# A change to a kernel

A Trainium2 kernel in raw Bass for eight cores. Each change is traced through the code before it is run; then its result is given, and at the end why.

## The inputs

From the reference program:

~~~python
D_MODEL = 2048
BATCH = 2
SEQ = 4096
DEPTH = 1
DEC_BATCH = 8
DEC_SEQ = 64
PAST_LEN = 4096
N_HEADS = 8
HEAD_DIM = 128
ATTN_W = N_HEADS * HEAD_DIM
CONV_CH = D_MODEL - ATTN_W
CONV_WIDTH = 3
IN_COLS = 3 * ATTN_W + 3 * CONV_CH
D_FF = ((8 * D_MODEL + 3 * 256 - 1) // (3 * 256)) * 256
QBLOCK = 128
EPS = 1e-6
def setup_inputs(seed: int = 0) -> dict:
    key = jax.random.key(seed)
    ks = jax.random.split(key, 20)
    f32 = jnp.float32
    nrm = lambda k, shape, s: jax.random.normal(k, shape, f32) * s
    return {
        "x_prompt": nrm(ks[0], (BATCH, SEQ, D_MODEL), 1.0),
        "x_sample": nrm(ks[1], (DEC_BATCH, DEC_SEQ, D_MODEL), 1.0),
        "cache_k": nrm(ks[2], (DEPTH, DEC_BATCH, PAST_LEN, N_HEADS, HEAD_DIM), 1.0),
        "cache_v": nrm(ks[3], (DEPTH, DEC_BATCH, PAST_LEN, N_HEADS, HEAD_DIM), 1.0),
        "state_conv": nrm(ks[4], (DEPTH, DEC_BATCH, CONV_WIDTH - 1, CONV_CH), 1.0),
        "g_norm1": 1.0 + nrm(ks[5], (DEPTH, D_MODEL), 0.01),
        "w_in": nrm(ks[6], (DEPTH, D_MODEL, IN_COLS), D_MODEL ** -0.5),
        "g_q": 1.0 + nrm(ks[7], (DEPTH, HEAD_DIM), 0.01),
        "g_k": 1.0 + nrm(ks[8], (DEPTH, HEAD_DIM), 0.01),
        "conv_w": nrm(ks[9], (DEPTH, CONV_WIDTH, CONV_CH), CONV_WIDTH ** -0.5),
        "g_attn_out": 1.0 + nrm(ks[10], (DEPTH, ATTN_W), 0.01),
        "g_conv_out": 1.0 + nrm(ks[11], (DEPTH, CONV_CH), 0.01),
        "w_out": nrm(ks[12], (DEPTH, D_MODEL, D_MODEL), D_MODEL ** -0.5),
        "g_norm2": 1.0 + nrm(ks[13], (DEPTH, D_MODEL), 0.01),
        "w_gate": nrm(ks[14], (DEPTH, D_MODEL, D_FF), D_MODEL ** -0.5),
        "w_up": nrm(ks[15], (DEPTH, D_MODEL, D_FF), D_MODEL ** -0.5),
        "w_down": nrm(ks[16], (DEPTH, D_FF, D_MODEL), D_FF ** -0.5),
    }
~~~

## The kernel

This version passes the check below. Parts that the changes do not touch are left out, as marked.

~~~python
import contextlib
import numpy as np
import ml_dtypes
import concourse.bass as bass
import concourse.mybir as mybir
from concourse.bass_utils import run_bass_kernel_spmd
F32 = mybir.dt.float32
BF = mybir.dt.bfloat16
AF = mybir.ActivationFunctionType
ALU = mybir.AluOpType
EPS = 1e-6
NEG = -30000.0
D = 2048
DFF = 5632
NOWN = 1088
NCV = 8 * 130 + 64
class Chain:
    def __init__(self, eng, sem):
        self.eng, self.sem, self.n = eng, sem, 0
    def step(self, ins):
        self.n += 1
        ins.then_inc(self.sem, 1)
    def settle(self):
        if self.n:
            self.eng.wait_ge(self.sem, self.n)
def build():
# ... lines 27 to 44 left out
    w_in_v = d["w_in"].rearrange("(kc p) n -> p kc n", p=128)
    with contextlib.ExitStack() as es:
        uid = [0]
        def sem(name, stack=None):
            uid[0] += 1
            return (stack or es).enter_context(nc.semaphore(f"{name}_{uid[0]}"))
        def sb(name, shape, dt, stack=None):
            uid[0] += 1
            return (stack or es).enter_context(nc.sbuf_tensor(f"{name}_{uid[0]}", list(shape), dt))
        def ps(name, shape, dt, stack):
            uid[0] += 1
            return stack.enter_context(nc.psum_tensor(f"{name}_{uid[0]}", list(shape), dt))
        identb = sb("identb", [128, 128], BF); negTb = sb("negTb", [128, 128], BF); negUb = sb("negUb", [128, 128], BF)
        maskpb = sb("maskpb", [128, 256], BF); masksb = sb("masksb", [128, 1024], BF); onesb = sb("onesbs", [128, 1], BF)
        gaT = sb("gaTs", [128, 8], F32); gcT = sb("gcTs", [128, 8], F32)
        cwT = sb("cwTs", [128, 24], F32); scT = sb("scTs", [128, 16], F32)
        gqs = sb("gqs", [128, 128], F32); gkb = sb("gkb", [128, 128], F32)
        ssq_a = sb("ssq_a", [128, 9], F32); ssq_c = sb("ssq_c", [128, 9], F32)
        ra = sb("ra", [128, 9], F32); rc = sb("rc", [128, 9], F32)
        lna = sb("lna", [128, 9], F32); lnc = sb("lnc", [128, 9], F32)
        def tr(pe, out, in_):
            return pe.transpose(out=out, in_=in_, identity=identb[:in_.shape[0], :in_.shape[0]])
        s_c = sem("c0")
# ... lines 68 to 70 left out
        with nc.Block() as blk:
            @blk.sync
            def _(sp):
                for nm, t in consts:
                    sp.dma_start(out=t[:], in_=d[nm][:, :]).then_inc(s_c, 16)
                sp.wait_ge(s_c, 16 * len(consts))
            @blk.vector
            def _(dve):
                dve.wait_ge(s_c, 16 * len(consts))
                dve.tensor_scalar(out=gqs[:], in0=gqs[:], scalar1=float(128.0 ** -0.5), scalar2=None, op0=ALU.mult)
        mblocks = [(m, 128) for m in range(8)] + [(8, 64)]
# ... lines 82 to 108 stand in the diff
        hnT = [sb(f"hnT{i}", [128, 16, 128], BF, es) for i in range(2)]
        hblk = [sb(f"hblk{i}", [128, 16, 130], BF, es) for i in range(2)]
        ss = [sb(f"ss{i}", [128, 1], F32, es) for i in range(2)]
# ... lines 112 to 120 left out
        kst = [sb(f"kTst{i}", [128, 8, 256], BF, es) for i in range(2)]
        vst = [sb(f"vst{i}", [128, 8, 2, 128], BF, es) for i in range(2)]
# ... lines 123 to 127 left out
        SMP = 32
# ... lines 129 to 141 left out
        s_x = [sem("xa"), sem("xb")]
# ... lines 143 to 148 left out
        use_of, release = {}, []
# ... lines 150 to 170 left out
        with nc.Block() as blk:
            @blk.sync
            def _(sp):
# ... lines 174 to 178 left out
                def store(bi):
# ... lines 180 to 191 left out
                    if bi < SMP and i2 == 1:
                        P = bi // 2
# ... lines 194 to 306 left out
            def _(dve):
# ... lines 308 to 323 left out
                def norm_half(bi, kind, o, dst, hf, r0, r1, g):
                    i2 = bi % 2
                    use = use_of[bi, kind]
                    for h in range(4):
                        c = hf * 512 + h * 128
                        ins = dve.scalar_tensor_tensor(out=dst[r0:r1, c:c + 128], in0=pKV[use % 4][r0:r1, h * 128:(h + 1) * 128],
# ... lines 330 to 362 left out
            def _(pe):
# ... lines 364 to 383 left out
                for bi in range(NB):
# ... lines 385 to 407 left out
                    if queries(bi):
                        pe.wait_ge(s_kn, kn_of[bi, "q1"])
                        if q_of[bi] >= 1:
                            pe.wait_ge(s_qT, q_of[bi])
# ... lines 412 to 438 stand in the diff
                top = 8 * s + 7
                for P in range(top, -1, -1):
                    c0 = max(0, P // 2 - 4 * s) * 128
                    units.append(dict(seq=len(seqs), first=P == top, last=P == 0, c0=c0, P=P, h=h, s=s,
                                      mask=P // 2 >= 4 * s and P % 2 == 1))
                seqs.append((h, s))
        first_smp = len(units)
        for P in range(16, -1, -1):
            units.append(dict(seq=len(seqs), first=P == 16, last=P == 0, c0=0, P=P, h=None, s=2, mask=False))
        seqs.append((None, 2))
        NU, NS = len(units), len(seqs)
# ... lines 450 to 461 stand in the diff
                for h in range(8):
                    b = h % 2
                    if h >= 2:
                        sp.wait_ge(s_O, last_of[2 * (h - 2) + 1] + 1)
                    for hf in range(2):
                        sp.dma_start(out=kTh[b][:, hf * 2048:(hf + 1) * 2048],
# ... lines 468 to 501 stand in the diff
                    else:
                        for hh in range(8):
                            ins = pool.tensor_scalar(out=mixA[:, hh, 1024:1088], in0=o32[b][:, hh * 64:(hh + 1) * 64],
                                                     scalar1=gaT[:, hh:hh + 1], scalar2=None, op0=ALU.mult)
                        ins.then_inc(s_mx, 1)
                    pool.wait_ge(s_sq, sq + 1)
# ... lines 508 to 534 stand in the diff
                    if ui >= 2:
                        pe.wait_ge(s_E, ui - 1)
# ... lines 537 to 572 left out
                def output(ui):
# ... lines 574 to 588 left out
                    else:
                        c = c_of(P)
                        pe.wait_ge(s_cv[c % 5], 16 * (c // 5 + 1))
                        for m in range(2):
                            for hh in range(8):
# ... lines 594 to 625 stand in the diff
                        act.wait_ge(s_S, it + 1)
                        if it >= 4:
                            act.wait_ge(s_w, it - 3)
                        act.activation(out=ef[it % 4][:, 0:3:2, c0:512],
                                       in_=pS[it % 2][:, :, c0:512], func=AF.Exp).then_inc(s_E, 1)
                    if 0 <= it - 2 < NU:
                        ui = it - 2
                        c0 = units[ui]['c0']
# ... lines 634 to 636 left out
                        act.activation(out=rr[ui % 2][:, c0:512], in_=pR[:, c0:512], func=AF.Exp).then_inc(s_R, 1)
                    if 0 <= it - 1 < NU:
                        ui = it - 1
# ... lines 640 to 854 stand in the diff
                pool.memset(ssq_c[64:128, 8:9], 1.0).then_inc(s_one, 1)
                for nn in range(4):
                    if nn >= 2:
                        pool.wait_ge(s_C, (nn - 1) * NM)
                    for half in range(2):
                        pool.dma_start(out=wo[nn % 2][:, half * 8:(half + 1) * 8, :],
                                       in_=w_out_v[:, half * 8:(half + 1) * 8, nn * 512:(nn + 1) * 512]).then_inc(s_wo[nn % 2], 16)
            @blk.scalar
            def _(act):
                ch = Chain(act, s_as)
                act.wait_ge(s_one, 2)
                for src, ln, dst in ((ssq_a, lna, ra), (ssq_c, lnc, rc)):
                    ch.step(act.activation(out=ln[:, :], in_=src[:, :], func=AF.Ln, scale=1.0 / 1024, bias=EPS))
                    ch.settle()
                    act.activation(out=dst[:, :], in_=ln[:, :], func=AF.Exp, scale=-0.5).then_inc(s_r, 1)
            @blk.tensor
            def _(pe):
                for c, (nn, m, R) in enumerate(work):
# ... lines 873 to 883 left out
                    for kc in range(8):
                        ins = pe.matmul(pC[b][:R, :], lhsT=mixC[:, kc, m * 128:m * 128 + R], rhs=wo[nn % 2][:, 8 + kc, :],
                                        start=kc == 0, stop=kc == 7)
                    ins.then_inc(s_C, 1)
            @blk.vector
            def _(dve):
                dve.wait_ge(s_r, 2)
# ... lines 891 to 896 stand in the diff
                    dve.wait_ge(s_fA, c + 1)
                    dve.wait_ge(s_C, c + 1)
                    dve.scalar_tensor_tensor(out=xs, in0=pC[b][:R, :], scalar=rc[:R, m:m + 1], in1=xs, op0=ALU.mult,
                                             op1=ALU.add).then_inc(s_fC, 1)
def stage_norm(nc, d, sb, ps, sem, tr, x1, mblocks, dstT):
    with contextlib.ExitStack() as es:
# ... lines 903 to 911 left out
        with nc.Block() as blk:
            @blk.sync
            def _(sp):
                sp.dma_start(out=gb[:], in_=d["g2bc"][:, :]).then_inc(s_g, 16)
            @blk.scalar
            def _(act):
                ch = Chain(act, s_as)
# ... lines 919 to 977 left out
        for G in range(NG + 1):
# ... lines 979 to 987 left out
                def load_w(G):
                    wi = G % 2
                    if G >= 2:
                        pool.wait_ge(s_up, (G - 1) * NGU)
                    pool.dma_start(out=wg[wi][:, :, :], in_=wgv[:, :, G * GW:(G + 1) * GW]).then_inc(s_wg[wi], 16)
                    pool.dma_start(out=wu[wi][:, :, :], in_=wuv[:, :, G * GW:(G + 1) * GW]).then_inc(s_wu[wi], 16)
# ... lines 994 to 1066 left out
            def _(sp):
                for m, R in mblocks:
                    sp.wait_ge(s_x, (NG - 1) * NDN + 4 * m + 4)
                    if m < 8:
                        sp.dma_start(out=d["y_p"][m * 128:(m + 1) * 128, :], in_=x1[:, m, :]).then_inc(s_y, 16)
                    else:
                        sp.dma_start(out=d["y_s"][:, :], in_=x1[:64, m, :]).then_inc(s_y, 16)
                sp.wait_ge(s_y, 16 * len(mblocks))
# ... lines 1075 to 1102 left out
        gaT=np.ascontiguousarray(f(g_attn_out)[0].reshape(8, 128).T),
        gcT=np.ascontiguousarray(f(g_conv_out)[0].reshape(8, 128).T),
        cwT=np.ascontiguousarray(f(conv_w)[0].reshape(3, 8, 128).transpose(2, 1, 0).reshape(128, 24)),
# ... lines 1106 to 1118 left out
    R = res.results
# ... lines 1120 to 1134 left out
~~~

## The check

Each version is built for the chip and then run in the instruction-level simulator with its race detector on. The run must end, and the outputs must be finite and agree with the reference within bounds. A version can fail by a data race, a semaphore race, a deadlock, NaN or inf, wrong values, a read of memory that it has not written, or a refusal by the build. The simulator fills memory that was never written with NaN and refuses most reads of bytes that still belong to an earlier tile. The race detector takes semaphore waits and drains, with what follows from them, as order. Queue order serves between TensorE's matmuls and transposes, except in the row-tile case below; on another engine it does not order a compute instruction's write after an earlier compute instruction's read, whatever the distance. It also counts as data races, when nothing orders them, two engines on one PSUM bank and 32-partition quadrant, reads included; two matmuls from different row tiles of one tiling mode into one bank and quadrant; and two Pool instructions in which different Q7 cores both read or both write the same 16 partitions, the cores being counted from each operand's start partition. A wait on an engine's compute instruction covers its earlier compute instructions. Most reads of SBUF or PSUM bytes last written under another tensor's name are refused, padding included.

## Change 1, to the kernel above

~~~diff
--- before.py
+++ after.py
@@ -82,27 +82,26 @@
         tiles = [(0, 512), (512, 512), (1024, 64)]
         with contextlib.ExitStack() as esM:
             mixA = sb("mixA", [128, 8, NOWN], BF, esM)
+            mixC = sb("mixC", [128, 8, NOWN], BF, esM)
             with contextlib.ExitStack() as esQ:
                 qT = sb("qTc", [128, 8, NOWN], BF, esQ)
                 knew = sb("knew", [128, 8, 128], BF, esQ)
                 vnew = sb("vnew", [128, 1024], BF, esQ)
-                stage_a(nc, d, sb, ps, sem, tr, w_in_v, mixA, qT, knew, vnew, gqs, gkb)
-                stage_attn(nc, d, sb, ps, sem, tr, qT, knew, vnew, identb, negTb, negUb, maskpb, masksb, onesb, gaT,
-                           mixA, ssq_a)
+                stage_a(nc, d, sb, ps, sem, tr, w_in_v, mixA, mixC, qT, knew, vnew, gqs, gkb)
+                stage_mix(nc, d, sb, ps, sem, tr, w_in_v, qT, knew, vnew, identb, negTb, negUb, maskpb, masksb, onesb, gaT,
+                          mixA, ssq_a, mixC, cwT, scT, gcT, ssq_c)
             with contextlib.ExitStack() as esC:
                 x1 = sb("x1", [128, 9, D], F32, esC)
-                with contextlib.ExitStack() as esC12:
-                    mixC = sb("mixC", [128, 8, NOWN], BF, esC12)
-                    stage_conv(nc, d, sb, ps, sem, w_in_v, mixC, x1, cwT, scT, gcT, onesb, ssq_c)
-                    stage_out(nc, d, sb, ps, sem, mblocks, mixA, mixC, x1, ssq_a, ssq_c, lna, lnc, ra, rc)
+                stage_out(nc, d, sb, ps, sem, mblocks, mixA, mixC, x1, ssq_a, ssq_c, lna, lnc, ra, rc)
                 h2T = sb("h2T", [128, 16, NOWN], BF, esC)
                 stage_norm(nc, d, sb, ps, sem, tr, x1, mblocks, h2T)
                 stage_ffn(nc, d, sb, ps, sem, tiles, mblocks, h2T, x1)
     return nc
-def stage_a(nc, d, sb, ps, sem, tr, w_in_v, spare, qT, knew, vnew, gqs, gkb):
+def stage_a(nc, d, sb, ps, sem, tr, w_in_v, spare0, spare1, qT, knew, vnew, gqs, gkb):
     with contextlib.ExitStack() as es:
-        w = [sb(f"wA{i}", [128, 16, 512], BF, es) for i in range(5)]
-        w.append(spare[:, :, :].rearrange("p a b -> p (a b)")[:, 0:8192].rearrange("p (k n) -> p k n", n=512))
+        w = [sb(f"wA{i}", [128, 16, 512], BF, es) for i in range(4)]
+        for t in (spare0, spare1):
+            w.append(t[:, :, :].rearrange("p a b -> p (a b)")[:, 0:8192].rearrange("p (k n) -> p k n", n=512))
         g1b = sb("g1b", [128, D], F32, es)
         xb = [sb(f"xb{i}", [128, D], F32, es) for i in range(2)]
         hn = [sb(f"hn{i}", [128, D], BF, es) for i in range(2)]
@@ -412,27 +411,37 @@
                         for h in range(8):
                             ins = tr(pe, pQT[:, h, :R], qbf[:R, h * 128:(h + 1) * 128])
                         ins.then_inc(s_trq, 1)
-def stage_attn(nc, d, sb, ps, sem, tr, qT, knew, vnew, identb, negTb, negUb, maskpb, masksb, onesb, gaT, mixA, ssq_a):
+def stage_mix(nc, d, sb, ps, sem, tr, w_in_v, qT, knew, vnew, identb, negTb, negUb, maskpb, masksb, onesb, gaT,
+              mixA, ssq_a, mixC, cwT, scT, gcT, ssq_c):
     with contextlib.ExitStack() as es:
         kTh = [sb(f"kTh{i}", [128, 4096], BF, es) for i in range(2)]
         Vh = [sb(f"Vh{i}", [128, 16, 256], BF, es) for i in range(2)]
         kst = [sb(f"kstc{i}", [128, 2, 1024], BF, es) for i in range(2)]
-        vst = [sb(f"vstc{i}", [128, 2, 1024], BF, es) for i in range(5)]
-        kTs = [sb(f"kTs{i}", [128, 16, 128], BF, es) for i in range(2)]
+        hTo = sb("hTo", [128, 16, NCV], BF, es)
+        flat = hTo[:, :, :].rearrange("p k t -> p (k t)")
+        vst = [flat[:, i * 2048:(i + 1) * 2048].rearrange("p (m n) -> p m n", m=2) for i in range(5)]
+        kTs = [flat[:, (5 + i) * 2048:(6 + i) * 2048].rearrange("p (a b) -> p a b", b=128) for i in range(2)]
+        wc = [sb(f"wc{i}", [128, 3, 16, 128], BF, es) for i in range(2)]
+        c32 = sb("c32", [128, 390], F32, es)
+        u32 = [sb(f"u32{i}", [128, 390], F32, es) for i in range(2)]
+        t1 = sb("t1", [128, 384], F32, es)
+        oc32 = [sb(f"oc32{i}", [128, 384], F32, es) for i in range(2)]
+        osqc = sb("osqc", [128, 384], F32, es)
+        cacc = sb("cacc", [128, NOWN], F32, es)
+        cpT = sb("cpT", [128, 16], F32, es); csT = sb("csT", [128, 16], F32, es)
         ef = [sb(f"ef{i}", [128, 3, 512], BF, es) for i in range(4)]
         tt = [sb(f"tt{i}", [128, 512], BF, es) for i in range(2)]
         lg = [sb(f"lg{i}", [128, 512], BF, es) for i in range(2)]
         rr = [sb(f"rr{i}", [128, 512], BF, es) for i in range(2)]
         wt = [sb(f"wt{i}", [128, 2, 512], BF, es) for i in range(3)]
         o32 = [sb(f"o32{i}", [128, 512], F32, es) for i in range(2)]
-        osq = [sb(f"osq{i}", [128, 512], F32, es) for i in range(2)]
-        oacc = sb("oacc", [128, 1152], F32, es)
-        osum = sb("osum", [128, 512], F32, es)
-        oh = sb("oh", [128, 1152], BF, es); ol = sb("ol", [128, 1152], BF, es)
+        osq = sb("osq", [128, 512], F32, es)
+        oacc = sb("oacc", [128, NOWN], F32, es)
         pS = [ps(f"pS{i}", [128, 2, 512], F32, es) for i in range(2)]
         pR = ps("pR", [128, 512], F32, es)
         pO = ps("pO", [128, 512], F32, es)
-        pC = ps("pC", [128, 16, 128], BF, es)
+        pX = [ps(f"pX{i}", [128, 512], F32, es) for i in range(2)]
+        pC = [t[:, :].bitcast(BF).rearrange("p (a b) -> p a b", b=128) for t in pX]
         units, seqs = [], []
         for h in range(8):
             for s in range(2):
@@ -450,12 +459,35 @@
         last_of = {u['seq']: ui for ui, u in enumerate(units) if u['last']}
         def c_of(P):
             return 15 - P
+        tiles = [(0, 390), (390, 390), (780, 324)]
+        work = [(g, ti) for g in range(8) for ti in range(3)]
+        order = (1, 2, 0)
+        fill, n = [0] * (NU + 3), 0
+        for it in range(first_smp - 6):
+            if it >= 18:
+                fill[it] = min({0: 8, 128: 7, 256: 6, 384: 4}[units[it]['c0']], 1152 - n)
+            if it == first_smp - 7:
+                fill[it] = 1152 - n
+            n += fill[it]
+        done, n = [], 0
+        for it in range(first_smp):
+            n += fill[it]
+            while len(done) < n // 16:
+                done.append(it)
+        at_u = [done[3 * c + 1] + 1 for c in range(24)]
+        at_o = [max(at_u[c] + 3, done[3 * c + 2] + 1) for c in range(24)]
         s_kvl = [[sem("kva0"), sem("kva1")], [sem("kvb0"), sem("kvb1")]]
         s_ck = [sem("ck0"), sem("ck1")]; s_cv = [sem(f"cv{i}") for i in range(5)]
         s_C = sem("C"); s_kTs = [sem("kTsA"), sem("kTsD")]
         s_S = sem("S"); s_E = sem("E"); s_f = sem("f"); s_T = sem("T"); s_L = sem("L"); s_tri = sem("tri"); s_R = sem("R")
         s_w = sem("w"); s_O = sem("O"); s_oc = sem("oc"); s_mx = sem("mx"); s_sq = sem("sq"); s_sum = sem("sum")
         s_hi = sem("hi"); s_M = sem("M"); s_ps = sem("ps")
+        s_h = [sem(f"hl{i}") for i in range(3)]; s_wc = [sem("wc0"), sem("wc1")]; s_G = sem("G"); s_c = sem("c32")
+        s_u = sem("u"); s_co = sem("co"); s_csq = sem("csq"); s_csum = sem("csum"); s_cs = sem("cs")
+        s_out = sem("cvo"); s_ds = sem("dsc")
+        release = []
+        for c in range(24):
+            release += [(s_c, c + 1), (s_u, c + 1), (s_co, c + 1)]
         with nc.Block() as blk:
             @blk.sync
             def _(sp):
@@ -468,34 +500,59 @@
                                      in_=d["k_keep"][h, :, hf * 2048:(hf + 1) * 2048]).then_inc(s_kvl[hf][b], 16)
                         sp.dma_start(out=Vh[b][:, hf * 8:(hf + 1) * 8, :],
                                      in_=d["v_keep"][h, :, hf * 8:(hf + 1) * 8, :]).then_inc(s_kvl[hf][b], 16)
+                    if h == 0:
+                        for ti, (T0, n) in enumerate(tiles):
+                            sp.dma_start(out=hTo[:, :, T0:T0 + n], in_=d["h_keep"][:, :, T0:T0 + n]).then_inc(s_h[ti], 16)
+                sp.wait_ge(s_cs, 16)
+                sp.dma_start(out=d["conv_pT"][:, :], in_=cpT[:, :]).then_inc(s_out, 16)
+                sp.dma_start(out=d["conv_sT"][:, :], in_=csT[:, :]).then_inc(s_out, 16)
+                sp.wait_ge(s_out, 32)
             @blk.gpsimd
             def _(pool):
                 ckv = d["ck"].rearrange("(P p m) n -> P p m n", p=128, m=2)
                 cvv = d["cv"].rearrange("(P p m) n -> P p m n", p=128, m=2)
-                def load_cache(P):
-                    c = c_of(P)
+                def load_keys(c):
                     if c >= 2:
                         pool.wait_ge(s_C, c - 1)
-                    pool.dma_start(out=kst[c % 2][:, :, :], in_=ckv[P]).then_inc(s_ck[c % 2], 16)
+                    pool.dma_start(out=kst[c % 2][:, :, :], in_=ckv[15 - c]).then_inc(s_ck[c % 2], 16)
+                def load_values(c):
                     if c >= 5:
                         pool.wait_ge(s_O, first_smp + c - 3)
-                    pool.dma_start(out=vst[c % 5][:, :, :], in_=cvv[P]).then_inc(s_cv[c % 5], 16)
-                load_cache(15)
-                load_cache(14)
-                load_cache(13)
-                pool.memset(oacc[:, 1088:1152], 0.0).then_inc(s_ps, 1)
-                for sq, (h, s) in enumerate(seqs):
+                    else:
+                        pool.wait_ge(s_G, 72)
+                    pool.dma_start(out=vst[c % 5][:, :, :], in_=cvv[15 - c]).then_inc(s_cv[c % 5], 16)
+                def load_w(g):
+                    if g >= 2:
+                        pool.wait_ge(s_G, 9 * (g - 1))
+                    for j in order:
+                        c0 = 3072 + 1024 * j + g * 128
+                        pool.dma_start(out=wc[g % 2][:, j, :, :], in_=w_in_v[:, :, c0:c0 + 128]).then_inc(s_wc[g % 2], 16)
+                def conv_out(c):
+                    g, ti = work[c]
+                    b = c % 2
+                    n = 384 if ti < 2 else 320
+                    pool.wait_ge(s_co, c + 1)
+                    if ti == 2:
+                        pool.tensor_copy(out=cpT[:, 2 * g:2 * g + 2], in_=u32[b][:, 258:260]).then_inc(s_cs, 1)
+                        pool.tensor_copy(out=csT[:, 2 * g:2 * g + 2], in_=u32[b][:, 324:326]).then_inc(s_cs, 1)
+                    if c >= 1:
+                        pool.wait_ge(s_csum, c)
+                    pool.tensor_scalar(out=mixC[:, g, ti * 384:ti * 384 + n], in0=oc32[b][:, :n], scalar1=gcT[:, g:g + 1], scalar2=None,
+                                       op0=ALU.mult)
+                    pool.tensor_tensor(out=osqc[:, :n], in0=oc32[b][:, :n], in1=oc32[b][:, :n], op=ALU.mult).then_inc(s_csq, 1)
+                    pool.wait_ge(s_csq, c + 1)
+                    acc = cacc[:, ti * 384:ti * 384 + n]
+                    if g == 0:
+                        pool.tensor_copy(out=acc, in_=osqc[:, :n]).then_inc(s_csum, 1)
+                    else:
+                        pool.tensor_tensor(out=acc, in0=acc, in1=osqc[:, :n], op=ALU.add).then_inc(s_csum, 1)
+                def attn_out(sq):
+                    h, s = seqs[sq]
                     b = sq % 2
-                    if sq == NS - 2:
-                        load_cache(12)
-                        load_cache(11)
-                    if sq == NS - 1:
-                        for P in range(10, -1, -1):
-                            load_cache(P)
                     pool.wait_ge(s_oc, sq + 1)
-                    if sq >= 2:
-                        pool.wait_ge(s_sum, sq - 1)
-                    pool.tensor_tensor(out=osq[b][:, :], in0=o32[b][:, :], in1=o32[b][:, :], op=ALU.mult).then_inc(s_sq, 1)
+                    if sq >= 1:
+                        pool.wait_ge(s_sum, sq)
+                    pool.tensor_tensor(out=osq[:, :], in0=o32[b][:, :], in1=o32[b][:, :], op=ALU.mult).then_inc(s_sq, 1)
                     if h is not None:
                         pool.tensor_scalar(out=mixA[:, h, s * 512:(s + 1) * 512], in0=o32[b][:, :], scalar1=gaT[:, h:h + 1],
                                            scalar2=None, op0=ALU.mult).then_inc(s_mx, 1)
@@ -508,27 +565,51 @@
                     if h is not None:
                         acc = oacc[:, s * 512:(s + 1) * 512]
                         if h == 0:
-                            pool.tensor_copy(out=acc, in_=osq[b][:, :]).then_inc(s_sum, 1)
+                            pool.tensor_copy(out=acc, in_=osq[:, :]).then_inc(s_sum, 1)
                         else:
-                            pool.wait_ge(s_sum, sq - 1)
-                            pool.tensor_tensor(out=acc, in0=acc, in1=osq[b][:, :], op=ALU.add).then_inc(s_sum, 1)
-                    else:
-                        pool.tensor_tensor(out=osum[:, 0:256], in0=osq[b][:, 0:256], in1=osq[b][:, 256:512], op=ALU.add).then_inc(s_ps, 1)
+                            pool.tensor_tensor(out=acc, in0=acc, in1=osq[:, :], op=ALU.add).then_inc(s_sum, 1)
+                    else:
+                        pool.tensor_tensor(out=osq[:, 0:256], in0=osq[:, 0:256], in1=osq[:, 256:512], op=ALU.add).then_inc(s_ps, 1)
+                        pool.wait_ge(s_ps, 1)
+                        pool.tensor_tensor(out=osq[:, 0:128], in0=osq[:, 0:128], in1=osq[:, 128:256], op=ALU.add).then_inc(s_ps, 1)
                         pool.wait_ge(s_ps, 2)
-                        pool.tensor_tensor(out=osum[:, 256:384], in0=osum[:, 0:128], in1=osum[:, 128:256], op=ALU.add).then_inc(s_ps, 1)
-                        pool.wait_ge(s_ps, 3)
-                        pool.tensor_tensor(out=oacc[:, 1024:1088], in0=osum[:, 256:320], in1=osum[:, 320:384], op=ALU.add).then_inc(s_sum, 1)
+                        pool.tensor_tensor(out=oacc[:, 1024:1088], in0=osq[:, 0:64], in1=osq[:, 64:128], op=ALU.add).then_inc(s_sum, 1)
+                load_w(0)
+                load_w(1)
+                for it in range(NU + 3):
+                    for c in range(24):
+                        if at_o[c] + 1 == it:
+                            conv_out(c)
+                    for g in range(2, 8):
+                        if done[9 * (g - 1) - 1] + 1 == it:
+                            load_w(g)
+                    if it == first_smp - 24:
+                        load_keys(0)
+                        load_keys(1)
+                    if it == first_smp:
+                        for c in range(5):
+                            load_values(c)
+                    if first_smp < it <= first_smp + 16:
+                        c = it - first_smp - 1
+                        if 2 <= c + 2 < 16:
+                            load_keys(c + 2)
+                        if 5 <= c < 16:
+                            load_values(c)
+                    if it >= 3 and units[it - 3]['last']:
+                        attn_out(units[it - 3]['seq'])
             @blk.tensor
             def _(pe):
                 def cache_keys(P):
                     c = c_of(P)
                     pe.wait_ge(s_ck[c % 2], 16 * (c // 2 + 1))
+                    if c == 0:
+                        pe.wait_ge(s_co, 24)
                     if c >= 1:
                         pe.wait_ge(s_kTs[0], c)
                         pe.wait_ge(s_kTs[1], c)
                     for h in range(8):
                         for m in range(2):
-                            ins = tr(pe, pC[:, 2 * h + m, :], kst[c % 2][:, m, h * 128:(h + 1) * 128])
+                            ins = tr(pe, pC[h // 4][:, 2 * (h % 4) + m, :], kst[c % 2][:, m, h * 128:(h + 1) * 128])
                     ins.then_inc(s_C, 1)
                 def scores(ui):
                     u = units[ui]; b = ui % 2; c0 = u['c0']; h = u['h']; P = u['P']
@@ -594,32 +675,55 @@
                                 ins = pe.matmul(pO[:, hh * 64:(hh + 1) * 64], lhsT=vst[c % 5][:, m, hh * 128:(hh + 1) * 128],
                                                 rhs=w[:, m, hh * 64:(hh + 1) * 64], start=False, stop=u['last'] and m == 1 and hh == 7)
                     ins.then_inc(s_O, 1)
-                cache_keys(15)
+                n_cv = [0]
+                def conv(count):
+                    for _ in range(count):
+                        k, kc = divmod(n_cv[0], 16)
+                        n_cv[0] += 1
+                        c, k3 = divmod(k, 3)
+                        g, ti = work[c]
+                        T0, n = tiles[ti]
+                        if kc == 0:
+                            if ti == 0 and k3 == 0:
+                                pe.wait_ge(s_wc[g % 2], 48 * (g // 2 + 1))
+                            if g == 0 and k3 == 0:
+                                pe.wait_ge(s_h[ti], 16)
+                            if k >= 2:
+                                pe.wait_ge(*release[k - 2])
+                        ins = pe.matmul(pX[k % 2][:, :n], lhsT=wc[g % 2][:, order[k3], kc, :], rhs=hTo[:, kc, T0:T0 + n],
+                                        start=kc == 0, stop=kc == 15)
+                        if kc == 15:
+                            ins.then_inc(s_G, 1)
                 scores(0)
                 for it in range(NU + 3):
                     if it + 1 < NU:
                         scores(it + 1)
-                        if it + 1 >= first_smp and 0 <= units[it + 1]['P'] - 1 < 15:
-                            cache_keys(units[it + 1]['P'] - 1)
-                    if 0 <= it - 3 < NU:
+                    if it - 3 >= 0:
                         output(it - 3)
+                    conv(fill[it] // 2)
+                    if it + 1 < NU and it + 1 >= first_smp and units[it + 1]['P'] >= 1:
+                        cache_keys(units[it + 1]['P'] - 1)
                     if 0 <= it - 2 < NU:
                         rest(it - 2)
+                    conv(fill[it] - fill[it] // 2)
                     if 0 <= it - 1 < NU:
                         triangle(it - 1)
-                pe.wait_ge(s_hi, 2)
-                for m in range(9):
-                    pe.matmul(pO[:, m:m + 1], lhsT=oh[:, m * 128:(m + 1) * 128], rhs=onesb[:, :], start=m == 0, stop=False)
-                    ins = pe.matmul(pO[:, m:m + 1], lhsT=ol[:, m * 128:(m + 1) * 128], rhs=onesb[:, :], start=False, stop=m == 8)
-                ins.then_inc(s_M, 1)
+                pe.wait_ge(s_hi, 4)
+                for acc, hi, lo in ((pO, ef[0], ef[1]), (pR, ef[2], ef[3])):
+                    hi = hi[:, :, :].rearrange("p a b -> p (a b)")
+                    lo = lo[:, :, :].rearrange("p a b -> p (a b)")
+                    for m in range(9):
+                        R = 128 if m < 8 else 64
+                        pe.matmul(acc[:R, m:m + 1], lhsT=hi[:, m * 128:m * 128 + R], rhs=onesb[:, :], start=True, stop=False)
+                        ins = pe.matmul(acc[:R, m:m + 1], lhsT=lo[:, m * 128:m * 128 + R], rhs=onesb[:, :], start=False, stop=True)
+                    ins.then_inc(s_M, 1)
             @blk.scalar
             def _(act):
                 def move_cache(c):
                     act.wait_ge(s_C, c + 1)
                     if c >= 2:
                         act.wait_ge(s_S, first_smp + c)
-                    act.activation(out=kTs[c % 2][:, 0:8, :], in_=pC[:, 0:8, :], func=AF.Copy).then_inc(s_kTs[0], 1)
-                move_cache(0)
+                    act.activation(out=kTs[c % 2][:, 0:8, :], in_=pC[0][:, :, :], func=AF.Copy).then_inc(s_kTs[0], 1)
                 for it in range(NU + 2):
                     if it < NU:
                         u = units[it]; c0 = u['c0']
@@ -640,215 +744,133 @@
                         c0 = units[ui]['c0']
                         act.wait_ge(s_T, ui + 1)
                         act.activation(out=lg[ui % 2][:, c0:512], in_=tt[ui % 2][:, c0:512], func=AF.Ln, bias=1.0).then_inc(s_L, 1)
-                    if it + 1 < NU and it + 1 >= first_smp and 0 <= units[it + 1]['P'] - 1 < 15:
+                    for c in range(24):
+                        if done[3 * c] == it:
+                            n = tiles[work[c][1]][1]
+                            act.wait_ge(s_G, 3 * c + 1)
+                            if c >= 1:
+                                act.wait_ge(s_u, c)
+                            act.activation(out=c32[:, :n], in_=pX[(3 * c) % 2][:, :n], func=AF.Copy).then_inc(s_c, 1)
+                    if it + 1 < NU and it + 1 >= first_smp and units[it + 1]['P'] >= 1:
                         move_cache(c_of(units[it + 1]['P'] - 1))
             @blk.vector
             def _(dve):
+                ch = Chain(dve, s_ds)
                 def move_cache(c):
                     dve.wait_ge(s_C, c + 1)
                     if c >= 2:
                         dve.wait_ge(s_S, first_smp + c)
-                    dve.tensor_copy(out=kTs[c % 2][:, 8:16, :], in_=pC[:, 8:16, :]).then_inc(s_kTs[1], 1)
-                move_cache(0)
+                    dve.tensor_copy(out=kTs[c % 2][:, 8:16, :], in_=pC[1][:, :, :]).then_inc(s_kTs[1], 1)
+                def blocks_of(c):
+                    u = u32[c % 2]
+                    if work[c][1] < 2:
+                        return [(u[:, 0:390].rearrange("p (b t) -> p b t", t=130), t1[:, 0:384].rearrange("p (b t) -> p b t", t=128), 128)]
+                    return [(u[:, 0:260].rearrange("p (b t) -> p b t", t=130), t1[:, 0:256].rearrange("p (b t) -> p b t", t=128), 128),
+                            (u[:, 260:326].rearrange("p (b t) -> p b t", t=66), t1[:, 256:320].rearrange("p (b t) -> p b t", t=64), 64)]
+                def conv_u(c):
+                    g, ti = work[c]
+                    u, ph = u32[c % 2], pX[(3 * c + 1) % 2]
+                    dve.wait_ge(s_c, c + 1)
+                    dve.wait_ge(s_G, 3 * c + 2)
+                    if c >= 3:
+                        dve.wait_ge(s_cs, 2 * (c // 3))
+                    if ti < 2:
+                        dve.tensor_tensor(out=u[:, :390], in0=ph[:, :390], in1=c32[:, :390], op=ALU.mult).then_inc(s_u, 1)
+                    else:
+                        dve.tensor_tensor(out=u[:, 0:260], in0=ph[:, 0:260], in1=c32[:, 0:260], op=ALU.mult)
+                        dve.tensor_copy(out=u[:, 260:262], in_=scT[:, 2 * g:2 * g + 2])
+                        dve.tensor_tensor(out=u[:, 262:326], in0=ph[:, 260:324], in1=c32[:, 260:324], op=ALU.mult).then_inc(s_u, 1)
+                def conv_tap(c, tap):
+                    g, ti = work[c]
+                    w = cwT[:, 3 * g + tap:3 * g + tap + 1]
+                    if tap == 2:
+                        dve.wait_ge(s_u, c + 1)
+                    ch.settle()
+                    for U, T, n in blocks_of(c):
+                        if tap == 2:
+                            ch.step(dve.tensor_scalar(out=T, in0=U[:, :, 2:2 + n], scalar1=w, scalar2=None, op0=ALU.mult))
+                        else:
+                            ch.step(dve.scalar_tensor_tensor(out=T, in0=U[:, :, tap:tap + n], scalar=w, in1=T, op0=ALU.mult, op1=ALU.add))
+                def conv_gate(c):
+                    g, ti = work[c]
+                    o, pb = oc32[c % 2], pX[(3 * c + 2) % 2]
+                    T = blocks_of(c)[0][1]
+                    dve.wait_ge(s_G, 3 * c + 3)
+                    if c >= 2:
+                        dve.wait_ge(s_csq, c - 1)
+                    ch.settle()
+                    if ti < 2:
+                        dve.tensor_tensor(out=o[:, 0:384].rearrange("p (b t) -> p b t", t=128),
+                                          in0=pb[:, 0:390].rearrange("p (b t) -> p b t", t=130)[:, :, 2:130], in1=T,
+                                          op=ALU.mult).then_inc(s_co, 1)
+                    else:
+                        dve.tensor_tensor(out=o[:, 0:256].rearrange("p (b t) -> p b t", t=128),
+                                          in0=pb[:, 0:260].rearrange("p (b t) -> p b t", t=130)[:, :, 2:130], in1=T, op=ALU.mult)
+                        dve.tensor_tensor(out=o[:, 256:320], in0=pb[:, 260:324], in1=t1[:, 256:320], op=ALU.mult).then_inc(s_co, 1)
                 for it in range(NU + 3):
-                    if 0 <= it - 1 < NU:
-                        ui = it - 1
-                        c0 = units[ui]['c0']
-                        e = ef[ui % 4]
-                        dve.wait_ge(s_E, ui + 1)
+                    if it < NU:
+                        c0 = units[it]['c0']
+                        e = ef[it % 4]
+                        dve.wait_ge(s_E, it + 1)
                         dve.scalar_tensor_tensor(out=e[:, 1, c0:512], in0=e[:, 0, c0:512], scalar=1.0, in1=e[:, 2, c0:512],
                                                  op0=ALU.add, op1=ALU.mult).then_inc(s_f, 1)
-                        dve.wait_ge(s_f, ui + 1)
-                        if ui >= 2:
-                            dve.wait_ge(s_L, ui - 1)
-                        dve.tensor_tensor(out=tt[ui % 2][:, c0:512], in0=e[:, 0, c0:512], in1=e[:, 1, c0:512], op=ALU.add).then_inc(s_T, 1)
-                    if it + 1 < NU and it + 1 >= first_smp and 0 <= units[it + 1]['P'] - 1 < 15:
-                        move_cache(c_of(units[it + 1]['P'] - 1))
+                        dve.wait_ge(s_f, it + 1)
+                        if it >= 2:
+                            dve.wait_ge(s_L, it - 1)
+                        dve.tensor_tensor(out=tt[it % 2][:, c0:512], in0=e[:, 0, c0:512], in1=e[:, 1, c0:512], op=ALU.add).then_inc(s_T, 1)
                     if 0 <= it - 2 < NU:
                         ui = it - 2
-                        u = units[ui]
-                        c0 = u['c0']
+                        c0 = units[ui]['c0']
                         n = 512 - c0
                         dve.wait_ge(s_R, ui + 1)
                         if ui >= 3:
                             dve.wait_ge(s_O, ui - 2)
                         dve.tensor_tensor(out=wt[ui % 3][:, :, c0:512], in0=ef[ui % 4][:, 0:2, c0:512],
                                           in1=rr[ui % 2][:, c0:512].unsqueeze(1).to_broadcast([128, 2, n]), op=ALU.mult).then_inc(s_w, 1)
-                    if 0 <= it - 3 < NU and units[it - 3]['last']:
+                    if it >= 3 and units[it - 3]['last']:
                         sq = units[it - 3]['seq']
                         dve.wait_ge(s_O, it - 2)
                         if sq >= 2:
                             dve.wait_ge(s_mx, sq - 1)
                         dve.tensor_copy(out=o32[sq % 2][:, :], in_=pO[:, :]).then_inc(s_oc, 1)
+                    for c in range(24):
+                        if it == at_u[c]:
+                            conv_u(c)
+                        if at_u[c] < it <= at_u[c] + 3:
+                            conv_tap(c, 2 - (it - at_u[c] - 1))
+                        if it == at_o[c]:
+                            conv_gate(c)
+                    if it + 1 < NU and it + 1 >= first_smp and units[it + 1]['P'] >= 1:
+                        move_cache(c_of(units[it + 1]['P'] - 1))
                 dve.wait_ge(s_sum, NS)
-                dve.wait_ge(s_ps, 1)
-                dve.tensor_copy(out=oh[:, :], in_=oacc[:, :]).then_inc(s_hi, 1)
-                dve.wait_ge(s_hi, 1)
-                dve.tensor_tensor(out=ol[:, :], in0=oacc[:, :], in1=oh[:, :], op=ALU.subtract).then_inc(s_hi, 1)
-                dve.wait_ge(s_M, 1)
-                dve.tensor_copy(out=ssq_a[:, :], in_=pO[:, 0:9])
-def stage_conv(nc, d, sb, ps, sem, w_in_v, mixC, x1, cwT, scT, gcT, onesb, ssq_c):
-    with contextlib.ExitStack() as es:
-        NP = 6
-        hTo = sb("hTo", [128, 16, NCV], BF, es)
-        wc = [sb(f"wc{i}", [128, 3, 16, 128], BF, es) for i in range(2)]
-        c32 = [sb(f"c32{i}", [128, 390], F32, es) for i in range(2)]
-        u32 = [sb(f"u32{i}", [128, 390], F32, es) for i in range(2)]
-        t1 = [sb(f"t1{i}", [128, 384], F32, es) for i in range(2)]
-        oc32 = [sb(f"oc32{i}", [128, 384], F32, es) for i in range(2)]
-        osq = [sb(f"osqc{i}", [128, 384], F32, es) for i in range(2)]
-        cacc = sb("cacc", [128, 1152], F32, es)
-        ch_ = sb("chi", [128, 1152], BF, es); cl_ = sb("clo", [128, 1152], BF, es)
-        cpT = sb("cpT", [128, 16], F32, es); csT = sb("csT", [128, 16], F32, es)
-        pG = [ps(f"pG{i}", [128, 512], F32, es) for i in range(NP)]
-        pQ = ps("pQ", [128, 16], F32, es)
-        s_h = [sem(f"hl{i}") for i in range(3)]; s_x = sem("xl")
-        s_wc = [sem("wc0"), sem("wc1")]; s_G = sem("G"); s_c = sem("c32"); s_u = sem("u"); s_us = sem("us"); s_oc = sem("oc")
-        s_sq = sem("sq"); s_sum = sem("sum"); s_cs = sem("cs"); s_out = sem("cvo"); s_ds = sem("dsc")
-        s_hi = sem("hic"); s_Q = sem("Q"); s_z = sem("zc")
-        tiles = [(0, 390), (390, 390), (780, 324)]
-        work = [(g, ti) for g in range(8) for ti in range(3)]
-        order = (1, 2, 0)
-        release = []
-        for c in range(24):
-            release += [(s_c, c + 1), (s_u, c + 1), (s_oc, c + 1)]
-        with nc.Block() as blk:
-            @blk.sync
-            def _(sp):
-                for ti, (T0, n) in enumerate(tiles):
-                    sp.dma_start(out=hTo[:, :, T0:T0 + n], in_=d["h_keep"][:, :, T0:T0 + n]).then_inc(s_h[ti], 16)
-                for m in range(8):
-                    sp.dma_start(out=x1[:, m, :], in_=d["x_own"][m * 128:(m + 1) * 128, :]).then_inc(s_x, 16)
-                sp.dma_start(out=x1[:64, 8, :], in_=d["x_smp"][:, :]).then_inc(s_x, 16)
-                sp.wait_ge(s_x, 16 * 9)
-                sp.wait_ge(s_cs, 16)
-                sp.dma_start(out=d["conv_pT"][:, :], in_=cpT[:, :]).then_inc(s_out, 16)
-                sp.dma_start(out=d["conv_sT"][:, :], in_=csT[:, :]).then_inc(s_out, 16)
-                sp.wait_ge(s_out, 32)
-            @blk.tensor
-            def _(pe):
-                for c, (g, ti) in enumerate(work):
-                    T0, n = tiles[ti]
-                    for k3, j in enumerate(order):
-                        k = 3 * c + k3
-                        if ti == 0 and k3 == 0:
-                            pe.wait_ge(s_wc[g % 2], 48 * (g // 2 + 1))
-                        if g == 0 and k3 == 0:
-                            pe.wait_ge(s_h[ti], 16)
-                        if k >= NP:
-                            pe.wait_ge(*release[k - NP])
-                        for kc in range(16):
-                            ins = pe.matmul(pG[k % NP][:, :n], lhsT=wc[g % 2][:, j, kc, :], rhs=hTo[:, kc, T0:T0 + n],
-                                            start=kc == 0, stop=kc == 15)
-                        ins.then_inc(s_G, 1)
-                pe.wait_ge(s_hi, 2)
-                for m in range(9):
-                    pe.matmul(pQ[:, m:m + 1], lhsT=ch_[:, m * 128:(m + 1) * 128], rhs=onesb[:, :], start=m == 0, stop=False)
-                    ins = pe.matmul(pQ[:, m:m + 1], lhsT=cl_[:, m * 128:(m + 1) * 128], rhs=onesb[:, :], start=False, stop=m == 8)
-                ins.then_inc(s_Q, 1)
-            @blk.scalar
-            def _(act):
-                for c, (g, ti) in enumerate(work):
-                    T0, n = tiles[ti]
-                    act.wait_ge(s_G, 3 * c + 1)
-                    if c >= 2:
-                        act.wait_ge(s_u, c - 1)
-                    act.activation(out=c32[c % 2][:, :n], in_=pG[(3 * c) % NP][:, :n], func=AF.Copy).then_inc(s_c, 1)
-            @blk.vector
-            def _(dve):
-                ch = Chain(dve, s_ds)
-                n_cs = 0
-                for c, (g, ti) in enumerate(work):
-                    T0, n = tiles[ti]
-                    b = c % 2
-                    u, t, o, cc = u32[b], t1[b], oc32[b], c32[b]
-                    ph, pb = pG[(3 * c + 1) % NP], pG[(3 * c + 2) % NP]
-                    dve.wait_ge(s_c, c + 1)
-                    dve.wait_ge(s_G, 3 * c + 2)
-                    if n_cs:
-                        dve.wait_ge(s_cs, n_cs)
-                    if ti < 2:
-                        dve.tensor_tensor(out=u[:, :390], in0=ph[:, :390], in1=cc[:, :390], op=ALU.mult).then_inc(s_u, 1)
-                        parts = [(u[:, 0:390].rearrange("p (b t) -> p b t", t=130), t[:, 0:384].rearrange("p (b t) -> p b t", t=128), 128)]
-                    else:
-                        dve.tensor_tensor(out=u[:, 0:260], in0=ph[:, 0:260], in1=cc[:, 0:260], op=ALU.mult)
-                        dve.tensor_copy(out=u[:, 260:262], in_=scT[:, 2 * g:2 * g + 2]).then_inc(s_us, 1)
-                        dve.tensor_tensor(out=u[:, 262:326], in0=ph[:, 260:324], in1=cc[:, 260:324], op=ALU.mult).then_inc(s_u, 1)
-                        parts = [(u[:, 0:260].rearrange("p (b t) -> p b t", t=130), t[:, 0:256].rearrange("p (b t) -> p b t", t=128), 128),
-                                 (u[:, 260:326].rearrange("p (b t) -> p b t", t=66), t[:, 256:320].rearrange("p (b t) -> p b t", t=64), 64)]
-                        n_cs += 2
-                    dve.wait_ge(s_u, c + 1)
-                    for U, T, w in parts:
-                        ch.step(dve.tensor_scalar(out=T, in0=U[:, :, 2:2 + w], scalar1=cwT[:, 3 * g + 2:3 * g + 3], scalar2=None,
-                                                  op0=ALU.mult))
-                    ch.settle()
-                    for tap in (1, 0):
-                        for U, T, w in parts:
-                            ch.step(dve.scalar_tensor_tensor(out=T, in0=U[:, :, tap:tap + w], scalar=cwT[:, 3 * g + tap:3 * g + tap + 1],
-                                                             in1=T, op0=ALU.mult, op1=ALU.add))
-                        ch.settle()
-                    dve.wait_ge(s_G, 3 * c + 3)
-                    if c >= 2:
-                        dve.wait_ge(s_sq, c - 1)
-                    if ti < 2:
-                        dve.tensor_tensor(out=o[:, 0:384].rearrange("p (b t) -> p b t", t=128),
-                                          in0=pb[:, 0:390].rearrange("p (b t) -> p b t", t=130)[:, :, 2:130], in1=parts[0][1],
-                                          op=ALU.mult).then_inc(s_oc, 1)
-                    else:
-                        dve.tensor_tensor(out=o[:, 0:256].rearrange("p (b t) -> p b t", t=128),
-                                          in0=pb[:, 0:260].rearrange("p (b t) -> p b t", t=130)[:, :, 2:130], in1=parts[0][1],
-                                          op=ALU.mult)
-                        dve.tensor_tensor(out=o[:, 256:320], in0=pb[:, 260:324], in1=t[:, 256:320], op=ALU.mult).then_inc(s_oc, 1)
-                dve.wait_ge(s_sum, 24)
-                dve.wait_ge(s_z, 1)
-                dve.tensor_copy(out=ch_[:, :], in_=cacc[:, :]).then_inc(s_hi, 1)
-                dve.wait_ge(s_hi, 1)
-                dve.tensor_tensor(out=cl_[:, :], in0=cacc[:, :], in1=ch_[:, :], op=ALU.subtract).then_inc(s_hi, 1)
-                dve.wait_ge(s_Q, 1)
-                dve.tensor_copy(out=ssq_c[:, :], in_=pQ[:, 0:9])
-            @blk.gpsimd
-            def _(pool):
-                def load_w(g):
-                    if g >= 2:
-                        pool.wait_ge(s_G, 9 * (g - 1))
-                    for j in order:
-                        c0 = 3072 + 1024 * j + g * 128
-                        pool.dma_start(out=wc[g % 2][:, j, :, :], in_=w_in_v[:, :, c0:c0 + 128]).then_inc(s_wc[g % 2], 16)
-                load_w(0)
-                load_w(1)
-                pool.memset(cacc[:, 1088:1152], 0.0).then_inc(s_z, 1)
-                for c, (g, ti) in enumerate(work):
-                    b = c % 2
-                    if ti == 0 and 1 <= g < 7:
-                        load_w(g + 1)
-                    n = 384 if ti < 2 else 320
-                    pool.wait_ge(s_oc, c + 1)
-                    if ti == 2:
-                        pool.tensor_copy(out=cpT[:, 2 * g:2 * g + 2], in_=u32[b][:, 258:260]).then_inc(s_cs, 1)
-                        pool.tensor_copy(out=csT[:, 2 * g:2 * g + 2], in_=u32[b][:, 324:326]).then_inc(s_cs, 1)
-                    if c >= 2:
-                        pool.wait_ge(s_sum, c - 1)
-                    pool.tensor_scalar(out=mixC[:, g, ti * 384:ti * 384 + n], in0=oc32[b][:, :n], scalar1=gcT[:, g:g + 1], scalar2=None,
-                                       op0=ALU.mult)
-                    pool.tensor_tensor(out=osq[b][:, :n], in0=oc32[b][:, :n], in1=oc32[b][:, :n], op=ALU.mult).then_inc(s_sq, 1)
-                    pool.wait_ge(s_sq, c + 1)
-                    acc = cacc[:, ti * 384:ti * 384 + n]
-                    if g == 0:
-                        pool.tensor_copy(out=acc, in_=osq[b][:, :n]).then_inc(s_sum, 1)
-                    else:
-                        pool.wait_ge(s_sum, c - 2)
-                        pool.tensor_tensor(out=acc, in0=acc, in1=osq[b][:, :n], op=ALU.add).then_inc(s_sum, 1)
+                dve.wait_ge(s_csum, 24)
+                for i, (acc, hi, lo) in enumerate(((oacc, ef[0], ef[1]), (cacc, ef[2], ef[3]))):
+                    hi = hi[:, :, :].rearrange("p a b -> p (a b)")
+                    lo = lo[:, :, :].rearrange("p a b -> p (a b)")
+                    dve.tensor_copy(out=hi[:, 0:NOWN], in_=acc[:, :]).then_inc(s_hi, 1)
+                    dve.wait_ge(s_hi, 2 * i + 1)
+                    dve.tensor_tensor(out=lo[:, 0:NOWN], in0=acc[:, :], in1=hi[:, 0:NOWN], op=ALU.subtract).then_inc(s_hi, 1)
+                dve.wait_ge(s_M, 2)
+                for acc, ssq in ((pO, ssq_a), (pR, ssq_c)):
+                    dve.tensor_copy(out=ssq[:, 0:8], in_=acc[:, 0:8])
+                    dve.tensor_copy(out=ssq[:64, 8:9], in_=acc[:64, 8:9])
 def stage_out(nc, d, sb, ps, sem, mblocks, mixA, mixC, x1, ssq_a, ssq_c, lna, lnc, ra, rc):
     with contextlib.ExitStack() as es:
         wo = [sb(f"wo{i}", [128, 16, 512], BF, es) for i in range(2)]
         pA = [ps(f"pA{i}", [128, 512], F32, es) for i in range(2)]
         pC = [ps(f"pC{i}", [128, 512], F32, es) for i in range(2)]
         w_out_v = d["w_out"].rearrange("(kc p) n -> p kc n", p=128)
+        s_x = [sem(f"xl{i}") for i in range(9)]
         s_one = sem("one"); s_wo = [sem("wo0"), sem("wo1")]; s_as = sem("aso"); s_r = sem("r"); s_A = sem("A"); s_C = sem("C")
         s_fA = sem("fA"); s_fC = sem("fC")
         NM = len(mblocks)
         work = [(nn, m, R) for nn in range(4) for m, R in mblocks]
         with nc.Block() as blk:
+            @blk.sync
+            def _(sp):
+                for m, R in mblocks:
+                    src = d["x_own"][m * 128:(m + 1) * 128, :] if m < 8 else d["x_smp"][:, :]
+                    sp.dma_start(out=x1[:R, m, :], in_=src).then_inc(s_x[m], 16)
             @blk.gpsimd
             def _(pool):
                 pool.memset(ssq_a[64:128, 8:9], 1.0).then_inc(s_one, 1)
@@ -891,6 +913,8 @@
                 for c, (nn, m, R) in enumerate(work):
                     b = c % 2
                     xs = x1[:R, m, nn * 512:(nn + 1) * 512]
+                    if nn == 0:
+                        dve.wait_ge(s_x[m], 16)
                     dve.wait_ge(s_A, c + 1)
                     dve.scalar_tensor_tensor(out=xs, in0=pA[b][:R, :], scalar=ra[:R, m:m + 1], in1=xs, op0=ALU.mult,
                                              op1=ALU.add).then_inc(s_fA, 1)
~~~

### Trace

1. Hunks in order.
- build: `mixC` moves up to `esM`; `stage_conv` is dropped and merged into `stage_mix`.
- stage_a: `w` has 4 own tiles plus views of `mixA` and `mixC`.
- stage_mix allocations: `hTo` with `vst`/`kTs` as views, conv buffers, single `osq`, two `pX` banks with `pC` as bf16 views.
- schedule: `fill`, `done`, `at_u`, `at_o`, `release`, new semaphores.
- sync: loads `hTo`, stores `cpT`/`csT`. gpsimd: `conv_out`, `attn_out`, `load_w`, `load_keys`, `load_values`.
- tensor: `conv(...)` twice per trip, `pC` split by bank, row sums into `pO` and `pR`.
- scalar: `c32` copy. vector: f/T one trip earlier, conv pieces, hi/lo in `ef`.
- stage_out: `x1` loads on nine semaphores.

2. SBUF of stage_mix, in bytes per partition. Constants 4794; `mixA`, `mixC`, `qT` 3 × 17408 = 52224; `knew`, `vnew` 4096: 61114. `kTh` 16384, `Vh` 16384, `kst` 8192: 102074. `hTo` 16·1104·2 = 35328, `wc` 24576: 161978. `c32` 1560, `u32` 3120, `t1` 1536, `oc32` 3072, `osqc` 1536, `cacc` 4352, `cpT`+`csT` 128: 177282. `ef` 12288, `tt`+`lg`+`rr` 6144, `wt` 6144, `o32` 4096, `osq` 2048, `oacc` 4352: 212354. The Trainium skill's SBUF page puts the usable space at about 208 KiB. That leaves about 500 bytes. Rounding each tile to 32 bytes adds 222 (212576); to 64, about 446 (212800). It fits, narrowly.

3. Other space. stage_a gains 17408 − 16384 = 1024 bytes. stage_norm and stage_ffn now carry `mixC`, 17408 more; their tiles are left out, so no total can be formed. PSUM: `pS` 4 banks, `pR`, `pO`, `pX` 2 make 8.

4. Schedule numbers. Per head, 24 units with fills 4,4,6,6,7,7,8,8, then 4,4,6,6,7,7, then ten 8s: 164. So `first_smp` = 192 and NU = 209. From it 18: six 8s give 48 by it 23; head h starts at 48 + 164(h−1). Before it 185 the count is 1140, so `fill[185]` = 12 and the total is 1152. `done` has 72 entries.

5. Can PE block itself in `pe.wait_ge(*release[k - 2])`? Job 3c+2 needs `s_c`, issued by ACT at `done[3c]`; at most 8 matmuls a trip put its start at least two trips later. Job 3c+3 needs `s_u` from DVE at `done[3c+1]+1`, and starts at least two trips after `done[3c+1]`. Job 3c+4 needs `s_co` at `at_o`, usually `done[3c+1]+4`: this is the tight one.

6. DVE at trip it passes `dve.wait_ge(s_R, ui + 1)` before `conv_gate`, and that needs PE's `triangle(it-2)`, which stands behind both conv parts of PE's trip it-1. So a start of job 3c+4 in a trip before `at_o` would deadlock. Let r be the count at `done[3c+1]` above 48c+32. In the 8-fill stretch the start is at position 8−r of trip `at_o`, the first half only for r ≥ 5.

7. By heads, start mod 48: 0, 20, 40, 12, 32, 4, 24. Head 1 at offset 84 gives r = 4; head 2 at 108, 0; head 3 at 92, 4; head 4 at 116, 0; head 5 at 100, 4; head 6 at 124, 0; head 7 at 108, 4, but that is c = 23 with no later job. r = 4 gives position 4, the first of the second half of trip `at_o`, not a trip before it. In the slower stretches: offset 20 (four fills 30) needs r > 2 and none has it; offset 64 with r = 4 sums to 32 exactly, which moves to the next trip; offset 70 has r = 2, offset 77 r = 1, and offset 140 r = 4 with sum 28, all exactly 32. Where `done[3c+2]+1` sets `at_o`, the start is at least `done[3c+2]+2`. No cycle.

8. Does another engine lag? Pool `conv_out(c)` runs at `at_o+1` and waits DVE's previous trip; `attn_out` waits the same trip's `s_oc`, which needs PE output. `conv_u(c)` needs `s_cs` from an earlier `conv_out`, `conv_out(c-1)` at the latest, whose pool trip is before `at_u[c]`. No cycle there either.

9. DVE reuse. `t1` is single: `conv_gate(c-1)` reads it and `conv_tap(c,2)` writes it. `dve.wait_ge(s_u, c + 1)` waits on `conv_u(c)`, issued after that gate (`at_u[c]` ≥ `at_o[c-1]`+1), and covers it. `u32[c%2]`: taps of c−2 were settled by `ch.settle()` in their gate; Pool's copies are covered by `2 * (c // 3)`. `oc32`: `s_csq` ≥ c−1. `c32`: ACT waits `s_u` ≥ c.

10. Pool reuse. `osqc` waits `s_csum` ≥ c and `osq` waits `s_sum` ≥ sq. In the sample sums, `s_ps` 1 then 2 separates each in-place add.

11. `hTo` views: 7·2048 = 14336 of 17664 elements, same tensor name. Values 0–4 wait `s_G` 72. Keys: PE waits `s_co` 24 (DVE trip 188) before the first transposes at trip 191, and ACT/DVE write `kTs` after `s_C`. Slot c ≥ 2 waits `s_S` 192+c: for c = 2, 194, the scores of unit 193, reader of c = 0. Value c = 5 waits `s_O` 194, output of unit 193, reader of c = 0.

12. Banks. `pC[0]` is read by ACT and `pC[1]` by DVE, separate banks. Before cache 0, `s_co` 24 covers all `pX` readers, since DVE had waited on `s_c`. Conv job k waits job k−2 in the same bank.

13. DVE one trip earlier: f(it) needs E(it), and ACT's E(it) waits `s_w` ≥ it−3, so wt(it−4) is done with `ef[it % 4]`. T(it) needs L(it−2), issued at ACT trip it−1. Sound.

14. Tail. `s_sum` 17 follows `s_oc`, hence `s_O`, hence `s_w`: all reads of `ef` are over. Hi/lo use 1088 of 1536 columns; `s_hi` steps 1 to 4. Each column does start then accumulate; a later start clears bits, not data, as the Trainium skill's PSUM page says. Row 8 uses 64 rows; `ssq` rows 64–127 come from the memsets.

15. `mixC` is written at 0–384, 384–768, 768–1088 for every g. `x1` waits `s_x[m]` at nn = 0 before its first use.

16. Weighing: no fault is found in the printed lines. The riskiest new access is PE's wait for `s_co` inside the interleaved conv, closed by job 3c+4 starting no earlier than trip `at_o`, with r never above 4. What remains open is space in stages whose tiles are left out. The forecast is a pass.

Verdict before the run: it passes the check (chance of passing: 77 in 100).

### Result

The version passed the check. It also gave the right result on a Trainium2 chip.

## Why change 1 passed

A near version deadlocked:

~~~text
DeadlockException: Deadlock detected!
simulate(): machine quiescent with 5 timeline(s) still parked — deadlock:
  Core 0: PE waits for DVE, DVE waits for PE.
  Core 0: PE is stuck at I-9835 (EventSemaphore, just before kernel.py:66): co_179 (Sem171) is 23 and must be >= 24. DVE I-14656 (TensorTensor, kernel.py:809) would add 1, but comes 48 instructions after I-14608, where DVE is stuck.
  Core 0: DVE is stuck at I-14608 (EventSemaphore, just before kernel.py:763): C_152 (Sem144) is 0 and must be >= 1. PE I-9851 (Matmult, kernel.py:66) would add 1, but comes 16 instructions after I-9835, where PE is stuck; 15 more instructions would add to it.
[cut]
~~~

From that version to this one:

~~~diff
--- before.py
+++ after.py
@@ -464,8 +464,8 @@
         order = (1, 2, 0)
         fill, n = [0] * (NU + 3), 0
-        for it in range(first_smp):
-            if units[it]['h'] >= 1:
-                fill[it] = {0: 8, 128: 7, 256: 6, 384: 4}[units[it]['c0']]
-            if it == first_smp - 1:
+        for it in range(first_smp - 6):
+            if it >= 18:
+                fill[it] = min({0: 8, 128: 7, 256: 6, 384: 4}[units[it]['c0']], 1152 - n)
+            if it == first_smp - 7:
                 fill[it] = 1152 - n
             n += fill[it]
@@ -715,6 +715,6 @@
                     for m in range(9):
                         R = 128 if m < 8 else 64
-                        pe.matmul(acc[:R, m:m + 1], lhsT=hi[:, m * 128:m * 128 + R], rhs=onesb[:, :], start=m == 0, stop=False)
-                        ins = pe.matmul(acc[:R, m:m + 1], lhsT=lo[:, m * 128:m * 128 + R], rhs=onesb[:, :], start=False, stop=m == 8)
+                        pe.matmul(acc[:R, m:m + 1], lhsT=hi[:, m * 128:m * 128 + R], rhs=onesb[:, :], start=True, stop=False)
+                        ins = pe.matmul(acc[:R, m:m + 1], lhsT=lo[:, m * 128:m * 128 + R], rhs=onesb[:, :], start=False, stop=True)
                     ins.then_inc(s_M, 1)
             @blk.scalar
~~~

The easiest place to break is the join between the convolution and the first cache keys, since `pC` is now a view of the `pX` banks. In trip 191 PE runs `cache_keys(15)`, which passes `pe.wait_ge(s_co, 24)` before its first transpose. In the same trip DVE runs `move_cache(0)`, which waits `s_C` ≥ 1, an increment PE gives only after that wait. So the 24th `conv_gate` must stand ahead of that `move_cache(0)` in DVE's stream.

`for it in range(first_smp - 6):` secures this. Filling starts at 18 and ends at 185; counts are 1132 after 183, 1140 after 184 and 1152 after 185. So `done[70]` is 184, `at_u[23]` is 185 and `at_o[23]` is 188.

The near version filled heads 1 to 7 up to `range(first_smp)`. There `done[70]` is 190, `at_u[23]` is 191 and `at_o[23]` is 194, three trips after DVE parks. The message agrees: `co_179` is 23, `C_152` is 0, and the DVE instruction that would add 1 comes 48 instructions after I-14608. The rule comes from the code and the message: each engine's stream is in order, so a wait cannot be met by something queued behind a wait for work that stands behind the waiter's own wait.

The trace in hindsight. Step 11 decided it: "(DVE trip 188) before the first transposes at trip 191". Step 16 ranked a different `s_co` wait as riskiest.

Steps 7 and 16, "r never above 4" in 16, rest on an incomplete list: in head 6 the boundary at offset 28 is passed at 34, so r = 6. The following fills 8, 8, 4, 4 total 24 and 26 are needed, so the job starts after trip `at_o`; step 7's "No cycle" stands.

Step 5, "at most 8 matmuls a trip": `fill[185]` is 12. Job 71 starts in trip 184, two after `done[69]` = 182, so nothing breaks.

The result settles the narrow margin of step 2 and the left-out tiles of step 3.

To carry over. When work is spread over another loop's trips on several in-order engines, compute the trip of its last increment and compare it with the trip where the waiting engine and the producing engine wait on each other; take remainders at every boundary, not a sample.
